# A change to a kernel

A Trainium2 kernel in Tile. Each change is traced through the code before it is run; then its result is given, and at the end why.

## The inputs

From the reference program:

~~~python
D_MODEL = 1024
BATCH = 1
SEQ = 1024
DEPTH = 1
DEC_BATCH = 8
DEC_SEQ = 8
PAST_LEN = 1024
PAGE_SIZE = 128
HEAD_DIM = 64
N_A = 4
N_B = 6
N_C = 6
W_A = N_A * HEAD_DIM
W_B = N_B * HEAD_DIM
W_C = N_C * HEAD_DIM
MIX = W_A + W_B + W_C
CHUNK = 128
Q_BLOCK = 128
D_FF = 256 * (-(-8 * D_MODEL // (3 * 256)))
N_IN = 2 * W_A + 3 * W_B + 3 * W_C + N_C
EPS = 1e-6
FORGET_BIAS = 2.0
NEG = -1e30
kernel_name = "hybrid_chunkmlp_stickbreak_fox_decode_step"
_drawn_inputs = setup_inputs
def setup_inputs(seed: int = 0) -> dict:
    key = jax.random.key(seed)
    ks = jax.random.split(key, 24)
    n_pages = PAST_LEN // PAGE_SIZE
    n_pool = (DEC_BATCH * n_pages * 5) // 4
    f32 = jnp.float32
    nrm = lambda k, s, sc=1.0: jax.random.normal(k, s, f32) * sc
    kv_shape_b = (DEPTH, n_pool, PAGE_SIZE, N_B, HEAD_DIM)
    kv_shape_c = (DEPTH, n_pool, PAGE_SIZE, N_C, HEAD_DIM)
    perm = jax.random.permutation(ks[7], n_pool)[:DEC_BATCH * n_pages]
    return {
        "x_prompt": nrm(ks[0], (BATCH, SEQ, D_MODEL)),
        "x_sample": nrm(ks[1], (DEC_BATCH, DEC_SEQ, D_MODEL)),
        "cache_sb_k": nrm(ks[2], kv_shape_b),
        "cache_sb_v": nrm(ks[3], kv_shape_b),
        "cache_fox_k": nrm(ks[4], kv_shape_c),
        "cache_fox_v": nrm(ks[5], kv_shape_c),
        "cache_fox_logf": jax.nn.log_sigmoid(FORGET_BIAS + nrm(ks[6], (DEPTH, n_pool, PAGE_SIZE, N_C))),
        "page_table": perm.reshape(DEC_BATCH, n_pages).astype(jnp.int32),
        "g_attn": 1.0 + nrm(ks[8], (DEPTH, D_MODEL), 0.02),
        "w_in": nrm(ks[9], (DEPTH, D_MODEL, N_IN), D_MODEL ** -0.5),
        "b_f": FORGET_BIAS + nrm(ks[10], (DEPTH, N_C), 0.1),
        "g_v": 1.0 + nrm(ks[11], (DEPTH, W_A), 0.02),
        "w_s": nrm(ks[12], (DEPTH, N_A, CHUNK, CHUNK), CHUNK ** -0.5),
        "b_s": 1.0 + nrm(ks[13], (DEPTH, N_A, CHUNK), 0.1),
        "g_mix": 1.0 + nrm(ks[14], (DEPTH, MIX), 0.02),
        "w_o": nrm(ks[15], (DEPTH, MIX, D_MODEL), MIX ** -0.5),
        "g_ffn": 1.0 + nrm(ks[16], (DEPTH, D_MODEL), 0.02),
        "w_ffn_in": nrm(ks[17], (DEPTH, D_MODEL, 2 * D_FF), D_MODEL ** -0.5),
        "w_ffn_out": nrm(ks[18], (DEPTH, D_FF, D_MODEL), D_FF ** -0.5),
        "g_final": 1.0 + nrm(ks[19], (D_MODEL,), 0.02),
    }
def setup_inputs(seed=0):
    import zlib
    import numpy as np
    out = dict(_drawn_inputs(seed))
    spreads = {}
    factors = {'g_attn': 2.897,
     'g_v': 7.867,
     'g_mix': 3.783,
     'g_ffn': 5.114,
     'g_final': 8.042,
     'b_f': 4.094}
    for name, (base, spread) in spreads.items():
        noise = np.random.default_rng([zlib.crc32(name.encode()), seed]).standard_normal(out[name].shape)
        drawn = base * np.exp(spread * noise) if base else spread * noise
        out[name] = __import__('jax').numpy.asarray(drawn.astype(out[name].dtype))
    for name, factor in factors.items():
        out[name] = (out[name] * factor).astype(out[name].dtype)
    return out
~~~

## The kernel

This version passes the check below. Parts that the changes do not touch are left out, as marked.

~~~python
from contextlib import ExitStack
import numpy as np
import concourse.bass as bass
import concourse.tile as tile
from concourse import mybir
from concourse.bass import ds
from concourse._compat import with_exitstack
F32 = mybir.dt.float32
F32R = mybir.dt.float32r
I32 = mybir.dt.int32
AF = mybir.ActivationFunctionType
OP = mybir.AluOpType
PSUM = bass.MemoryType.PSUM
DRAM = bass.MemoryType.DRAM
D = 1024
KT = 8
SP_ = 1024
NS = 64
NTOK = SP_ + NS
NTILE = 9
CHUNKS = ((0, 384), (384, 384), (768, 320))
DFF = 2816
NFF = DFF // 128
EPS = 1e-6
# ... lines 25 to 30 stand in the diff
LAG, XSB = 4, 2
CRB, OPB, WOB, WCI = 4, 9, 5, 0
SVL, KLA, VLA = 7, 1, 2
A_PV, A_TR = 5, 2
RING = {"at": 5, "at_s": 2, "at_g": 2, "vh": 4, "kt": 3, "kr": 3, "vr": 3, "sa_x": 3, "vo": 2, "zn": 2, "hl": 2,
        "k32": 2, "ko": 2, "vt": 1, "wraw": 2, "wsplit": 5, "pvt": 2, "sl": 2}
ORDER = (0, 2, 1)
FG = (0, 2, 4)
VD, VL = (1,), (1, 2)
NBANK = {"a": 3, "b": 5}
BANKS = {"pqk": "a", "ptok": "a", "kout": "a", "apv": "a", "sqk": "a", "satr": "a", "spv": "a", "prod": "a",
         "fgu": "a", "spread": "b", "fgt": "b", "aqk": "b", "atr": "b", "str": "b", "spick": "b", "gate": "b",
         "stat": "b", "fout": "b"}
C_ID, C_TRI, C_ONE, C_BT, C_SJ, C_PX, C_ROW, C_NSB, C_NFX, C_END, C_SEL = (
    0, 128, 256, 384, 448, 512, 576, 584, 840, 1096, 1096)
def make_consts():
    c = np.zeros((128, C_SEL + SP_), np.float32)
    i = np.arange(128)
    c[:, C_ID:C_ID + 128] = np.eye(128)
# ... lines 50 to 53 left out
    s2, t2 = np.arange(64) // 8, np.arange(64) % 8
    for sp in range(4):
        own = (2 * sp + i // 64)[:, None] == s2[None, :]
        c[:, C_NSB + sp * 64:C_NSB + sp * 64 + 64] = np.where(own & (t2[None, :] < t[:, None]), 0.0, -BIG)
        c[:, C_NFX + sp * 64:C_NFX + sp * 64 + 64] = np.where(own & (t2[None, :] <= t[:, None]), 0.0, BIG)
    c[:, C_ROW:C_ROW + 8] = (2 * (i % 16))[:, None]
    same = s2[:, None] == s2[None, :]
    c[:64, C_BT:C_BT + 64] = same & (t2[:, None] <= t2[None, :])
    c[:64, C_SJ:C_SJ + 64] = same
    c[:64, C_PX:C_PX + 64] = same & (t2[:, None] < t2[None, :])
    c[:16, C_SEL:] = i[:16, None] // 2 == np.arange(SP_)[None, :] // 128
    return c
def conduct(streams, first=False):
    live = [[g, float(total), 0.0] for g, total in streams]
    while live:
# ... lines 69 to 72 left out
        elif first:
# ... lines 74 to 77 left out
def tile_decode_step(ctx, tc, x_prompt, x_sample, cache_sb_k, cache_sb_v, cache_fox_k, cache_fox_v,
                     cache_fox_logf, page_table, g_attn, w_in, b_f, g_v, w_s, b_s, g_mix, w_o, g_ffn,
                     w_ffn_in, w_ffn_out, g_final, consts,
# ... lines 81 to 83 left out
    V, A, G, T, S = nc.vector, nc.scalar, nc.gpsimd, nc.tensor, nc.sync
    def f(ap):
        return ap.bitcast(F32)
    def pool(stack, name, bufs=1, space=None, side=None):
        kw = {} if space is None else {"space": space}
        if space is not DRAM:
            kw["reuse_waits"] = "tile"
        return stack.enter_context(tc.tile_pool(name=name, bufs=bufs, side=side, **kw))
    xp = x_prompt[0]
    xs_ = x_sample.rearrange("s t d -> (s t) d")
    def x_rows(i):
        return xp[i * 128:(i + 1) * 128, :] if i < 8 else xs_
    def rows(i):
        return 128 if i < 8 else 64
    def bcast(ap1, n, width, off=0):
        return bass.AP(tensor=ap1.tensor, offset=ap1.offset + off, ap=[[0, n], [1, width]])
    cst = pool(ctx, "cst")
    dr = pool(ctx, "dr", 1, DRAM)
    ct = cst.tile([128, C_NSB], F32, name="ct")
    ident = ct[:, C_ID:C_ID + 128]
    ga = cst.tile([128, 8], F32, name="ga")
    nhalf = cst.tile([128, 32], F32, name="nhalf")
    G.memset(nhalf, -0.5)
    small = pool(ctx, "small", 4)
    def rstd_of(dst, ss, width):
        n, w = ss.shape[0], ss.shape[1]
        V.tensor_scalar(ss, ss, 1.0 / width, EPS, op0=OP.mult, op1=OP.add)
        G.tensor_tensor(dst, ss, nhalf[0:n, 0:w], op=OP.pow)
    qs, ks = {}, {}
    for g in range(2):
        for p in range(3):
            qs[g, p] = dr.tile([2, 128, SP_], F32, name=f"qs{g}{p}")
            ks[g, p] = dr.tile([2, 128, SP_], F32, name=f"ks{g}{p}")
    vs = [dr.tile([SP_, 6, 128], F32, name=f"vs{g}") for g in range(2)]
    cat = [dr.tile([128, NTOK], F32, name=f"cat{k}") for k in range(8)]
    linv = dr.tile([6, SP_], F32, name="linv")
    fscr = dr.tile([6, SP_], F32, name="fscr")
    frow = dr.tile([6, 8, 2, SP_], F32, name="frow")
    zs = [dr.tile([6, NS, NS], F32, name=f"zs{g}") for g in range(2)]
# ... lines 123 to 128 stand in the diff
    ptc = cst.tile([64, 1], I32, name="ptc")
    bfb = cst.tile([128, 6], F32, name="bfb")
    fraw = cst.tile([128, 6, 9], F32, name="fraw")
    G.memset(fraw, 0.0)
    lf = cst.tile([128, 6, 9], F32, name="lf")
    Fp = cst.tile([128, 6, 8], F32, name="Fp")
    fref = cst.tile([48, 2], F32, name="fref")
    fq = cst.tile([128, 4], F32, name="fq")
    rr = fraw[:, 0:3]
    pkv = ExitStack()
    kv = pool(pkv, "kv")
    kn, vn, qn = {}, {}, {}
    for g in range(2):
        kn[g] = kv.tile([128, 3, 2, 64], F32R, name=f"kn{g}")
        qn[g] = kv.tile([128, 3, 2, 64], F32R, name=f"qn{g}")
        vn[g] = kv.tile([128, 2, 384], F32R, name=f"vn{g}")
        G.memset(f(vn[g][64:128]), 0.0)
    ps = pool(ctx, "ps", 1, PSUM)
    def bank(shape, use):
        return ps.tile(shape, F32, name=use, tag=BANKS[use], bufs=NBANK[BANKS[use]])
    pin = ExitStack()
    xpool = pool(pin, "xpool")
    xh = xpool.tile([128, KT, NTOK], F32R, name="xh")
    xl = xpool.tile([128, KT, NTOK], F32R, name="xl")
    x8 = xpool.tile([128, KT, 2 * NS], F32R, name="x8")
    def norm(xt, n, gb, pl):
        xs2 = pl.tile([128, D], F32, name="xs2", tag="xs2", bufs=XSB)
        ss = small.tile([128, 1], F32, name="ss")
        A.activation(xs2[0:n], xt[0:n], AF.Square, accum_out=ss[0:n])
        rs = small.tile([128, 1], F32, name="rs")
        rstd_of(rs[0:n], ss[0:n], D)
        if gb is None:
            V.tensor_scalar(xs2[0:n], xt[0:n], rs[0:n], None, op0=OP.mult)
        else:
            V.scalar_tensor_tensor(xs2[0:n], xt[0:n], rs[0:n], gb[0:n], op0=OP.mult, op1=OP.mult)
        return xs2
    def spread(xs2, n, i, hi, lo):
        for kk in range(2):
            pt = bank([128, 4, 128], "spread")
            for k in range(4):
                c = (kk * 4 + k) * 128
                T.transpose(pt[:, k, 0:n], xs2[0:n, c:c + 128], ident[0:n, 0:n])
            o = slice(i * 128, i * 128 + n)
            A.copy(hi[:, kk * 4:kk * 4 + 4, o], pt[:, :, 0:n])
            V.tensor_tensor(lo[:, kk * 4:kk * 4 + 4, o], pt[:, :, 0:n], f(hi[:, kk * 4:kk * 4 + 4, o]),
                            op=OP.subtract)
    wpool = pool(pin, "wpool")
    ev = pool(pin, "ev")
    class Win:
        def __init__(self, c0, w):
            self.c0, self.w, self.raw, self.hi, self.lo = c0, w, [], [], []
        def load(self):
            kp = len(self.raw)
            raw = wpool.tile([128, 2, 390], F32, name="wraw", bufs=RING["wraw"])
            S.dma_start(raw[:, :, 0:self.w], w_in[0, kp * 256:(kp + 1) * 256, self.c0:self.c0 + self.w].rearrange(
                "(k p) c -> p k c", p=128))
            self.raw.append(raw)
        def split(self):
            w, raw = self.w, self.raw[len(self.hi)]
            h = wpool.tile([128, 2, 390], F32R, name="wh", bufs=WB)
            l = wpool.tile([128, 2, 390], F32R, name="wl", bufs=WB)
            for k in range(2):
                gk = ga[:, len(self.hi) * 2 + k:len(self.hi) * 2 + k + 1]
                A.activation(h[:, k, 0:w], raw[:, k, 0:w], AF.Copy, scale=gk)
                V.scalar_tensor_tensor(l[:, k, 0:w], raw[:, k, 0:w], gk, f(h[:, k, 0:w]), op0=OP.mult, op1=OP.subtract)
            self.hi.append(h)
            self.lo.append(l)
        def start(self, n=4):
            while len(self.hi) < n:
                if len(self.raw) < 4:
                    self.load()
                self.split()
    def ahead(nxt):
        if nxt is None:
            return
        nxt.split()
        if len(nxt.raw) < 4:
            nxt.load()
    WB = RING["wsplit"]
    def proj_qk(win, g, is_k, nxt=None):
# ... lines 209 to 211 left out
        def rows_out(k32, t0, npr, p, ci):
            pt = bank([128, 4, 128], "kout")
            nb = npr // 128
            for b in range(nb):
                T.transpose(pt[:, b, :], k32[:, b * 128:b * 128 + 128], ident)
            ko = ev.tile([128, 3, 128], F32, name="ko", bufs=RING["ko"])
            A.copy(ko[:, 0:nb], pt[:, 0:nb])
            dst = (p_sb_k, p_fox_k)[g][0, 0, t0:t0 + npr, 2 * p:2 * p + 2, :]
            S.dma_start(dst.rearrange("(b p) h d -> p b (h d)", p=128), ko[:, 0:nb])
            if ci == 2:
                pt = bank([128, 4, 128], "kout")
                T.transpose(pt[0:64, 0, :], k32[:, 256:320], ident)
                ko = ev.tile([128, 3, 128], F32, name="ko", bufs=RING["ko"])
                V.tensor_copy(ko[0:64, 0], pt[0:64, 0])
                dst = (s_sb_k, s_fox_k)[g][0, :, :, 2 * p:2 * p + 2, :]
                S.dma_start(dst.rearrange("s t h d -> (s t) (h d)"), ko[0:64, 0])
        win.start()
        for p in range(3):
            cs = slice(p * 128, p * 128 + 128)
            for ci, (t0, n) in enumerate(CHUNKS):
                o = slice(t0, t0 + n)
                pm = bank([128, 512], "pqk")
                if p == 2 and ci == 0 and nxt:
                    nxt.load()
                    nxt.load()
                for k in range(KT):
                    wh, wl = win.hi[k // 2][:, k % 2, cs], win.lo[k // 2][:, k % 2, cs]
                    T.matmul(pm[:, 0:n], lhsT=wh, rhs=xh[:, k, o], start=k == 0, stop=False)
                    T.matmul(pm[:, 0:n], lhsT=wh, rhs=xl[:, k, o], start=False, stop=False)
                    T.matmul(pm[:, 0:n], lhsT=wl, rhs=xh[:, k, o], start=False, stop=k == KT - 1)
                    if p == 2 and ((ci == 2 and k % 2 and k < 7) or (ci == 1 and k == 7)):
                        ahead(nxt)
                    if k == 1 and post:
                        rows_out(*post.pop(0))
                    yield 3 * n / 2400
                hl = ev.tile([128, 2, 384], F32R, name="hl", bufs=RING["hl"])
                if is_k:
                    k32 = ev.tile([128, 390], F32, name="k32", bufs=RING["k32"])
                    A.copy(k32[:, 0:n], pm[:, 0:n])
                    V.tensor_copy(hl[:, 0, 0:n], k32[:, 0:n])
                    G.tensor_tensor(hl[:, 1, 0:n], k32[:, 0:n], f(hl[:, 0, 0:n]), op=OP.subtract)
                else:
                    A.activation(hl[:, 0, 0:n], pm[:, 0:n], AF.Copy, scale=sc)
                    V.scalar_tensor_tensor(hl[:, 1, 0:n], pm[:, 0:n], sc, f(hl[:, 0, 0:n]), op0=OP.mult,
                                           op1=OP.subtract)
                npr = min(n, SP_ - t0)
                S.dma_start(scr[g, p][:, :, t0:t0 + npr].rearrange("a p t -> p a t"), f(hl[:, :, 0:npr]))
                if ci == 2:
# ... lines 260 to 263 left out
                if is_k:
                    post.append((k32, t0, npr, p, ci))
        while post:
            rows_out(*post.pop(0))
    def join(pm, w):
        t = ev.tile([128, 390], F32, name="k32", bufs=RING["k32"])
        A.copy(t[0:64, 0:w], pm[64:128, 0:w])
        V.tensor_tensor(t[0:64, 0:w], pm[0:64, 0:w], t[0:64, 0:w], op=OP.add)
        return t
    def proj_tok(win, i, pm, nxt=None):
        n, w = rows(i), win.w
        o = slice(i * 128, i * 128 + n)
        if i == NTILE - 3 and nxt:
            nxt.load()
            nxt.load()
        for k in range(KT):
            wh, wl = win.hi[k // 2][:, k % 2, 0:w], win.lo[k // 2][:, k % 2, 0:w]
            if i < 8:
                T.matmul(pm[:, 0:w], lhsT=xh[:, k, o], rhs=wh, start=k == 0, stop=False)
                T.matmul(pm[:, 0:w], lhsT=xh[:, k, o], rhs=wl, start=False, stop=False)
                T.matmul(pm[:, 0:w], lhsT=xl[:, k, o], rhs=wh, start=False, stop=k == KT - 1)
            else:
                T.matmul(pm[:, 0:w], lhsT=x8[:, k], rhs=wh, start=k == 0, stop=False)
                T.matmul(pm[:, 0:w], lhsT=x8[:, k], rhs=wl, start=False, stop=k == KT - 1)
            if (i == NTILE - 1 and k % 2 and k < 7) or (i == NTILE - 2 and k == 7):
# ... lines 289 to 320 left out
        V.tensor_tensor(fraw, fraw, bfb.unsqueeze(2).to_broadcast([128, 6, 9]), op=OP.add)
        V.scalar_tensor_tensor(fw, fraw, -1.0, fraw, op0=OP.mult, op1=OP.min)
        A.activation(fe, fw, AF.Exp)
        V.tensor_scalar(fw, fe, 2.0, None, op0=OP.add)
        V.reciprocal(fw, fw)
        V.tensor_tensor(fe, fe, fw, op=OP.mult)
        V.tensor_tensor(f2, fe, fe, op=OP.mult)
# ... lines 328 to 331 left out
        V.scalar_tensor_tensor(fw, fw, 2.0, fe, op0=OP.add, op1=OP.mult)
        V.scalar_tensor_tensor(lf, fraw, 0.0, fw, op0=OP.min, op1=OP.subtract)
# ... lines 334 to 338 left out
        G.indirect_dma_start(out=lg, out_offset=None, in_=cache_fox_logf[0].rearrange("n p h -> n (p h)"),
                             in_offset=bass.IndirectOffsetOnAxis(ap=ptc[:, 0:1], axis=0))
        return lg
    def forget_sums(ev, lg):
# ... lines 343 to 354 left out
        pt = bank([128, 4, 128], "fgt")
        T.transpose(pt[0:48, 0, :], Fp.rearrange("p h i -> p (h i)"), ident)
        ft = ev.tile([128, 390], F32, name="k32", bufs=RING["k32"])[0:48, 0:128]
# ... lines 358 to 365 left out
        tt = ev.tile([64, 6], F32, name="tt")
# ... lines 367 to 373 left out
        V.tensor_tensor(fg, fg, px.unsqueeze(2).to_broadcast([64, 6, 128]), op=OP.add)
# ... lines 375 to 377 left out
        pt = bank([128, 4, 128], "fgt")
# ... lines 379 to 386 left out
        for t0 in range(0, SP_, 256):
# ... lines 388 to 396 left out
    def prompt_attention(g, pa, pc=None):
# ... lines 398 to 435 left out
        def qk(i):
# ... lines 437 to 443 left out
            if g:
                mn = state[i]["mn"] = small.tile([128, 2], F32, name="mn", bufs=6)
                hi, lo, kl = x["qq"][:, qsl], x["ql"][:, qsl], x["kf"]
            else:
                q, o = x["q", qb // 4], slice(qb % 4 * 128, qb % 4 * 128 + 128)
                hi, lo, kl = q[:, 0, o], q[:, 1, o], x["kk"]
            cks = chunks_of(n)
            state[i]["nc"] = len(cks)
            for ci, (c0, cw) in enumerate(cks):
# ... lines 453 to 456 left out
                if g:
                    z0 = SP_ - n + c0
                    V.tensor_tensor_reduce(st_[:, c0:c0 + w], pz[:, 0:w], cz[:, z0:z0 + w], 1.0,
                                           3.0e38 if ci == 0 else mn[:, 0:1], op0=OP.add, op1=OP.min,
                                           accum_out=mn[:, ci:ci + 1])
# ... lines 462 to 475 left out
        def soft(i):
# ... lines 477 to 479 left out
            if g:
                mn, nc_ = state[i]["mn"], state[i]["nc"]
                A.activation(gt[:, 0:n], st_[:, 0:n], AF.Exp, scale=-1.0, bias=mn[:, nc_ - 1:nc_],
                             accum_out=lsum[:, h, qb:qb + 1])
# ... lines 484 to 489 left out
        def tr(i):
# ... lines 491 to 493 left out
            for b0 in range(0, qb + 1, 4):
                m = min(4, qb + 1 - b0)
                pt = bank([128, 4, 128], "atr")
                for b in range(m):
                    T.transpose(pt[:, b, :], gt[:, (b0 + b) * 128:(b0 + b) * 128 + 128], ident)
                at = pa.tile([128, 4, 2, 128], F32R, name="at", bufs=RING["at"])
# ... lines 500 to 511 left out
        def out(i):
            h, qb = blocks[i]
            if g and qb == 7:
                pt = bank([128, 4, 128], "atr")
# ... lines 516 to 557 left out
        G.indirect_dma_start(out=dst, out_offset=None, in_=src[0].rearrange("n (b r) h d -> (n b) (r h d)", r=4),
                             in_offset=bass.IndirectOffsetOnAxis(ap=idx[:, hf, s:s + 1], axis=0))
    def sample_attention(sa):
        cks_, cvs_ = (cache_sb_k, cache_fox_k), (cache_sb_v, cache_fox_v)
        sos, kts, scs, gts, ats, vhs, krs, vrs, pzs, pvs, mns, dts = ({} for _ in range(12))
        def where_k(t):
            return 1 - t // 16, t // 4 % 4, t % 2, t // 2 % 2
        def k_load(t):
            g, sp, si, hf = where_k(t)
# ... lines 567 to 575 left out
        def build_q(u):
            g, sp = 1 - u // 4, u % 4
            qv = qz[:, 0:1200].rearrange("p (x c) -> p x c", c=400)
            for e in range(2):
                er = slice(e * 64, e * 64 + 64)
                for si in range(2):
                    src = f(qn[g][er, :, :, (2 * sp + si) * 8:(2 * sp + si) * 8 + 8])
# ... lines 583 to 610 left out
        def k_tr(t, p):
            if p == 0:
                kts[t] = []
            pt = bank([128, 4, 128], "str")
# ... lines 615 to 623 left out
        def begin(u):
            g, sp = 1 - u // 4, u % 4
            scs[u] = sa.tile([128, NTOK + 8], F32, name="sa_x", bufs=RING["sa_x"])
            if g == 0:
                gts[u] = sa.tile([128, NTOK + 8], F32, name="sa_x", bufs=RING["sa_x"])
# ... lines 629 to 639 left out
        def qk(t):
            g, sp, si, hf = where_k(t)
# ... lines 642 to 650 left out
            if si:
                pz = pzs.pop(t // 2).rearrange("q (r p) -> q r p", p=128)
                sc = by_row(scs[u])[:, hf * 4:hf * 4 + 4]
                if g:
                    mn = mns[u]
                    V.tensor_tensor_reduce(sc, pz, by_row(dts[u])[:, hf * 4:hf * 4 + 4], 1.0,
                                           mn[:, 0:1] if hf else 3.0e38, op0=OP.add, op1=OP.min,
                                           accum_out=mn[:, hf:hf + 1])
# ... lines 659 to 661 left out
        def qk_new(u):
# ... lines 663 to 665 left out
            if g:
                mn = mns[u]
                V.tensor_tensor_reduce(sc, z, dts.pop(u)[:, SP_:NTOK], 1.0, mn[:, 1:2], op0=OP.add, op1=OP.min,
                                       accum_out=mn[:, 2:3])
# ... lines 670 to 675 left out
        def soft(u):
            g = 1 - u // 4
            sc = scs[u]
            if g:
                l = small.tile([128, 2], F32, name="l", bufs=6)
                A.activation(sc[:, 0:NTOK], sc[:, 0:NTOK], AF.Exp, scale=-1.0, bias=mns.pop(u)[:, 2:3],
                             accum_out=l[:, 0:1])
# ... lines 683 to 689 left out
        def a_tr(u):
# ... lines 691 to 693 left out
            for b0 in (0, 4, 8):
                m = 4 if b0 < 8 else 1
                kk_ = 128 if b0 < 8 else 64
                pt = bank([128, 4, 128], "satr")
# ... lines 698 to 703 left out
        def v_load(t):
            g, sp, si, hf = where(t)
# ... lines 706 to 712 left out
        def value(t, j):
            g, sp, si, hf = where(t)
# ... lines 715 to 724 left out
        def value_out(t):
            g, sp, si, hf = where(t)
# ... lines 727 to 730 left out
        def value_pick(t, vo):
            g, sp, si, hf = where(t)
# ... lines 733 to 735 left out
            pt = bank([128, 4, 128], "spick")
# ... lines 737 to 739 left out
            for e in range(2):
                er = slice(e * 64, e * 64 + 64)
                dst = sos[g][er, :, s * 8:s * 8 + 8]
# ... lines 743 to 799 left out
    def proj_a(win, win2, nxt):
# ... lines 801 to 816 left out
        for i in range(NTILE):
# ... lines 818 to 827 left out
            src = pm if i < 8 else join(pm, 256)
# ... lines 829 to 831 left out
        for i in range(NTILE):
# ... lines 833 to 837 left out
            src = pm if i < 8 else join(pm, 256)
            va = ev.tile([128, 390], F32, name="k32", bufs=RING["k32"])
            A.activation(va[0:n, 0:256], src[0:n, 0:256], AF.Gelu_apprx_tanh)
            jk = gp.tile([128, 256], F32, name="jk", bufs=2)
            ss = small.tile([128, 1], F32, name="ss")
            A.activation(jk[0:n, 0:256], va[0:n, 0:256], AF.Square, accum_out=ss[0:n])
            rs = small.tile([128, 1], F32, name="rs")
# ... lines 845 to 854 left out
    def gates(gp):
# ... lines 856 to 862 left out
        G.affine_select(wsr, wsr, pattern=[[0, 4], [-1, 128]], compare_op=OP.is_ge, fill=0.0, base=0,
                        channel_multiplier=1)
        pt = bank([128, 4, 128], "gate")
        for g in range(4):
            T.transpose(pt[:, g, :], wsr[:, g, :], ident)
        wt = gp.tile([128, 4, 128], F32, name="wt")
        V.tensor_copy(wt, pt)
        wth = gp.tile([128, 4, 128], F32R, name="wth")
        wtl = gp.tile([128, 4, 128], F32R, name="wtl")
        A.copy(wth, wt)
        V.tensor_tensor(wtl, wt, f(wth), op=OP.subtract)
        bd = gp.tile([64, 4, 64], F32, name="bd")
        G.memset(bd, 0.0)
# ... lines 876 to 878 left out
    def gmlp(gp, bsc, bss, wth, wtl, bd):
        for g in range(4):
            pm = bank([128, 512], "gate")
# ... lines 882 to 886 left out
            V.scalar_tensor_tensor(ug, pm.rearrange("p (c d) -> p c d", d=64), bsc[:, g:g + 1], ug, op0=OP.add,
                                   op1=OP.mult)
            pm = bank([128, 512], "gate")
            T.matmul(pm[0:64, 0:64], lhsT=bd[:, g], rhs=vas[:, g * 64:g * 64 + 64], start=True, stop=True)
            ug = uu[0:64, 8, g * 64:g * 64 + 64]
            V.scalar_tensor_tensor(ug, pm[0:64, 0:64], bss[:, g:g + 1], ug, op0=OP.add, op1=OP.mult)
        at = gp.tile([128, 2, NTOK], F32, name="aT")
        for i in range(NTILE):
            n = rows(i)
            pt = bank([128, 4, 128], "gate")
            for b in range(2):
                T.transpose(pt[:, b, 0:n], uu[0:n, i, b * 128:b * 128 + 128], ident[0:n, 0:n])
            A.copy(at[:, :, i * 128:i * 128 + n], pt[:, 0:2, 0:n])
# ... lines 900 to 903 left out
    def prepare():
# ... lines 905 to 907 left out
        V.scalar_tensor_tensor(idx[:, 0], pgs, 32.0, ct[:, C_ROW:C_ROW + 8], op0=OP.mult, op1=OP.add)
        V.tensor_scalar(idx[:, 1], idx[:, 0], 1.0, None, op0=OP.add)
        S.dma_start(ptc, page_table.rearrange("s (j o) -> (s j) o", o=1))
        S.dma_start(bfb, bcast(b_f[0], 128, 6))
        s32 = gp.tile([128, D], F32, name="xt", bufs=3)
        S.dma_start(s32[0:16], consts[0:16, C_SEL:C_SEL + SP_])
        for t0, w in ((0, 768), (768, 256)):
            sr = ev.tile([128, 2, 384], F32R, name="hl", bufs=RING["hl"]).rearrange("p a c -> p (a c)")
            V.tensor_copy(sr[0:16, 0:w], s32[0:16, t0:t0 + w])
            S.dma_start(sel[:, t0:t0 + w], f(sr[0:16, 0:w]))
    def run(gen):
        while True:
# ... lines 920 to 923 left out
    with ExitStack() as st:
# ... lines 925 to 939 left out
    ppa = ExitStack()
    pa = pool(ppa, "pa", side="right")
# ... lines 942 to 955 left out
    def merge(mp, y):
        def stats(gi, i0, i1, sq, mp=mp):
            n = 128
            pss = bank([128, 512], "stat")
# ... lines 960 to 963 left out
            V.tensor_scalar(rv[0:n, i0:i1], pss[0:n, i0:i1], 1.0 / GRP[gi][2], EPS, op0=OP.mult, op1=OP.add)
            G.tensor_tensor(rr[0:n, gi, i0:i1], rv[0:n, i0:i1], nhalf[0:n, i0:i1], op=OP.pow)
        def operands(gi, t0, w, mp=mp, wd=384, crb=CRB, opb=OPB):
            k0, k1 = GRP[gi][0:2]
            m = min(w, SP_ - t0)
# ... lines 969 to 971 left out
            for k in range(k0, k1):
                cr = mp.tile([128, wd], F32, name="cr", bufs=crb)[:, 0:w]
                S.dma_start(cr, cat[k][:, t0:t0 + w])
                if gi == 2:
                    lr = mp.tile([128, wd], F32, name="lr", bufs=1)[:, 0:m]
                    for e in range(2):
                        S.dma_start(lr[e * 64:e * 64 + 64],
                                    linv[2 * (k - k0) + e, t0:t0 + m].unsqueeze(0).to_broadcast([64, m]))
                    V.tensor_tensor(cr[:, 0:m], cr[:, 0:m], lr, op=OP.mult)
                hi = mp.tile([128, wd], F32R, name="ch", bufs=opb)
                A.activation(hi[:, 0:w], cr, AF.Copy, scale=gm[:, k:k + 1])
                lo = None
                if m:
                    lo = mp.tile([128, wd], F32R, name="cl", bufs=opb)
                    V.scalar_tensor_tensor(lo[:, 0:m], cr[:, 0:m], gm[:, k:k + 1], f(hi[:, 0:m]), op0=OP.mult,
                                           op1=OP.subtract)
                if m < w:
                    V.scalar_tensor_tensor(hi[:, w:w + NS], cr[:, m:w], gm[:, k:k + 1], f(hi[:, m:w]), op0=OP.mult,
                                           op1=OP.subtract)
                his.append(hi)
                los.append(lo)
                if k == k0:
                    A.activation(sq, cr, AF.Square)
                else:
                    A.activation(cr, cr, AF.Square)
                    G.tensor_tensor(sq, sq, cr, op=OP.add)
            if m < w:
                G.tensor_copy(sqt[:, w:w + NS], sqt[:, m:w])
            return his, los, sqt
        def weights(gi, hf, mp=mp, wob=WOB):
            hs = slice(hf * 512, hf * 512 + 512)
            hi, lo = [], []
            for k in range(*GRP[gi][0:2]):
                raw = mp.tile([128, 512], F32, name="wor", bufs=2)
                S.dma_start(raw, w_o[0, k * 128:k * 128 + 128, hs])
                h_ = mp.tile([128, 512], F32R, name="woh", bufs=wob)
                l_ = mp.tile([128, 512], F32R, name="wol", bufs=wob)
                A.copy(h_, raw)
                V.tensor_tensor(l_, raw, f(h_), op=OP.subtract)
                hi.append(h_)
                lo.append(l_)
            return hi, lo
        def product(gi, i, hf, xs, ws, o, meanwhile=None):
            n, hs, m = 128, slice(hf * 512, hf * 512 + 512), len(xs[0])
            pm = bank([128, 512], "prod")
            for k in range(m):
                T.matmul(pm, lhsT=xs[0][k][:, o], rhs=ws[0][k], start=k == 0, stop=False)
                T.matmul(pm, lhsT=xs[0][k][:, o], rhs=ws[1][k], start=False, stop=i == 8 and k == m - 1)
                if i < 8:
# ... lines 1021 to 1027 stand in the diff
            t0, n = CHUNKS[ci]
            return min(n, (SP_ if gi == 1 else NTOK) - t0)
        def last(pl):
            hi, lo, sq = operands(1, SP_, NS, pl, 2 * NS, 2, 3)
            for hf in (0, 1):
                product(1, 8, hf, (hi, lo), weights(1, hf, pl, 2), slice(0, 128),
                        None if hf else lambda: stats(1, 8, 9, sq, pl))
        ends.append(last)
        xs = {}
        xs[ORDER[0], 0] = operands(ORDER[0], 0, width(ORDER[0], 0))
        ws = weights(ORDER[0], 0)
        for ci in (1, 2):
            xs[ORDER[0], ci] = operands(ORDER[0], CHUNKS[ci][0], width(ORDER[0], ci))
        yield AHEAD
        for j, gi in enumerate(ORDER):
            for hf in range(2):
                nxt = ORDER[j + 1] if hf and j < 2 else None
                for ci in range(3):
                    t0, w = CHUNKS[ci][0], width(gi, ci)
                    hi, lo, sq = xs[gi, ci]
                    def scales():
                        stats(gi, t0 // 128, min(t0 + w, SP_) // 128, sq)
                        if w == 320:
                            stats(gi, 8, 9, sq[:, 256:384])
# ... lines 1052 to 1058 stand in the diff
                            whole(i)
                    if nxt is not None:
                        while nxt == 2 and not done[1]:
                            yield 0.5
                        xs[nxt, ci] = operands(nxt, t0, width(nxt, ci))
                    if ci == WCI:
                        if hf == 0:
                            wn = weights(gi, 1)
                        elif nxt is not None:
                            wn = weights(nxt, 0)
                ws = wn
    done = [False, False]
    att = attend()
    conduct([(att, P_W2[0]), (proj_c(), P_W2[1])], True)
    pin.close()
    psa = ExitStack()
    sa = pool(psa, "sa")
    ppc = ExitStack()
    pcs.append(pool(ppc, "pc", side="right"))
    sam = sample_attention(sa)
# ... lines 1079 to 1090 stand in the diff
    mg = merge(mp, y)
    conduct([(sam, P_W3B[0]), (mg, P_W3B[1])], True)
# ... lines 1093 to 1138 stand in the diff
        dst = y_prompt[0, i * 128:i * 128 + 128] if i < 8 else y_sample.rearrange("s t d -> (s t) d")
# ... lines 1140 to 1149 stand in the diff
        if f0 == 2 * FCH:
            S.dma_start(gfin, bcast(g_final, 128, D))
# ... lines 1152 to 1203 stand in the diff
            o = slice(i * 128, i * 128 + 128)
            for hf in range(2):
                hs = slice(hf * 512, hf * 512 + 512)
                pm = bank([128, 512], "fout")
                for q in range(nf):
                    end = q == nf - 1
                    T.matmul(pm, lhsT=gh[q][:, o], rhs=wh2[q][:, hs], start=q == 0, stop=False)
# ... lines 1211 to 1222 stand in the diff
_KV = [((1, 1, 1024, 6, 64), "float32")] * 4 + [((1, 1, 1024, 6), "float32")]
_SKV = [((1, 8, 8, 6, 64), "float32")] * 4 + [((1, 8, 8, 6), "float32")]
_OUTS = [((1, 1024, 1024), "float32"), ((8, 8, 1024), "float32")] + _KV + _SKV + [((1, 8, 8, 256), "float32")]
def kernel(**inputs):
    import concourse.bacc as _bacc
    from concourse.bass_utils import run_bass_kernel_spmd as _run
    nc = _bacc.Bacc("TRN2", target_bir_lowering=False, num_devices=1)
    arrays, args = {}, []
    given = {name: np.ascontiguousarray(inputs[name]) for name in _INS}
    given["consts"] = make_consts()
    for name, a in given.items():
        arrays[f"in_{name}_dram"] = a
        args.append(nc.dram_tensor(f"in_{name}_dram", a.shape, mybir.dt.from_np(a.dtype), kind="ExternalInput").ap())
    for i, (shape, dtype) in enumerate(_OUTS):
        dt = mybir.dt.from_np(np.dtype(dtype))
        args.append(nc.dram_tensor(f"out_{i}_dram", shape, dt, kind="ExternalOutput").ap())
    with tile.TileContext(nc, **_TC) as tc:
        tile_decode_step(tc, *args)
    r = _run(nc, [arrays], core_ids=[0])
    return tuple(r.results[0][f"out_{i}_dram"] for i in range(len(_OUTS)))
~~~

## The check

Each version is built for the chip and then run in the instruction-level simulator with its race detector on. The run must end, and the outputs must be finite and agree with the reference within bounds. A version can fail by a data race, a semaphore race, a deadlock, NaN or inf, wrong values, a read of memory that it has not written, or a refusal by the build. The simulator fills memory that was never written with NaN and refuses most reads of bytes that still belong to an earlier tile. Tile gives a tile its slot at its first write; tiles of one tag take their slots in the order in which the code first writes them, while other ready work may be reordered; a deadlock over slots is found when the kernel is built.

## Change 1, to the kernel above

~~~diff
--- before.py
+++ after.py
@@ -25,6 +25,8 @@
 BIG = 1e30
 NPG = 80
 FCH = 2
+HT = NTOK // 2
+RAWB, WSB, FOB = 2, 8, 4
 _TC = {"schedule_with_timeline_sim": True}
 P_W2, P_W3A, P_W3B = (67, 108), (85, 120), (75, 100)
 AHEAD, FQ, PQ0 = 20, 42, 16
@@ -123,6 +125,8 @@
     sel = dr.tile([16, SP_], F32, name="sel")
     fsp = dr.tile([6, 8, SP_], F32, name="fsp")
     fsn = dr.tile([6, 64], F32, name="fsn")
+    gs = [dr.tile([128, NTOK], F32, name=f"gs{j}") for j in range(NFF)]
+    ysc = [dr.tile([128, D], F32, name=f"ysc{i}") for i in range(8)]
     gm = cst.tile([128, 8], F32, name="gm")
     pgs = cst.tile([128, 8], I32, name="pgs")
     idx = cst.tile([128, 2, 8], I32, name="idx")
@@ -1021,7 +1025,7 @@
                     T.matmul(pm, lhsT=xs[1][k][:, o], rhs=ws[0][k], start=False, stop=k == m - 1)
             if meanwhile is not None:
                 meanwhile()
-            V.scalar_tensor_tensor(y[0:n, i, hs], pm[0:n], rr[0:n, gi, i:i + 1], y[0:n, i, hs], op0=OP.mult,
+            V.scalar_tensor_tensor(y[i][0:n, hs], pm[0:n], rr[0:n, gi, i:i + 1], y[i][0:n, hs], op0=OP.mult,
                                    op1=OP.add)
             return (0.65 if i < 8 else 0.43) * m
         def width(gi, ci):
@@ -1052,7 +1056,7 @@
                     for i in range(t0 // 128, (t0 + w + 127) // 128):
                         c = i * 128 - t0
                         if j == 0 and hf == 0:
-                            S.dma_start(y[0:rows(i), i], x_rows(i))
+                            S.dma_start(y[i][0:rows(i)], x_rows(i))
                         yield product(gi, i, hf, (hi, lo), ws, slice(c, c + 128),
                                       scales if hf == 0 and c == 0 else None)
                         if j == 2 and hf and i < 8:
@@ -1079,12 +1083,14 @@
     conduct([(att, P_W3A[0]), (sam, P_W3A[1])], True)
     ppc.close()
     ppa.close()
-    ypool = pool(ctx, "ypool", side="right")
-    y = ypool.tile([128, NTILE, D], F32, name="y")
+    y8 = pool(ctx, "y8pool", side="right").tile([128, D], F32, name="y8")
+    pyy = ExitStack()
+    ypool = pool(pyy, "ypool", side="right")
+    y = [ypool.tile([128, D], F32, name=f"y{i}") for i in range(8)] + [y8]
     pmp = ExitStack()
     mp = pool(pmp, "mp", side="right")
     ends = []
-    G.memset(y[64:128, 8], 0.0)
+    G.memset(y8[64:128], 0.0)
     whole_ = []
     def whole(i):
         whole_.append(i)
@@ -1093,46 +1099,230 @@
     run(sam)
     psa.close()
     pkv.close()
-    fp = pool(ctx, "fp", side="left")
-    xh2 = fp.tile([128, KT, NTOK], F32R, name="xh2")
-    xl2 = fp.tile([128, KT, NTOK], F32R, name="xl2")
+    pfp = ExitStack()
+    fp = pool(pfp, "fp", side="left")
+    XH, XL = {}, {}
+    for th, dh in ((0, 0), (0, 1), (1, 1), (1, 0)):
+        XH[dh, th] = fp.tile([128, 4, HT], F32R, name=f"xh{dh}{th}")
+        XL[dh, th] = fp.tile([128, 4, HT], F32R, name=f"xl{dh}{th}")
     pxin = ExitStack()
     xin = pool(pxin, "xin2")
     gfb = xin.tile([128, D], F32, name="gfb")
     S.dma_start(gfb, bcast(g_ffn[0], 128, D))
     xn = []
+    def spread_halves(xs2, n, i):
+        for dh in range(2):
+            pt = bank([128, 4, 128], "spread")
+            for k in range(4):
+                c = (dh * 4 + k) * 128
+                T.transpose(pt[:, k, 0:n], xs2[0:n, c:c + 128], ident[0:n, 0:n])
+            t0 = i * 128
+            for th in range(2):
+                a, b = max(t0, th * HT), min(t0 + n, th * HT + HT)
+                if a < b:
+                    o, src = slice(a - th * HT, b - th * HT), pt[:, :, a - t0:b - t0]
+                    A.copy(XH[dh, th][:, :, o], src)
+                    V.tensor_tensor(XL[dh, th][:, :, o], src, f(XH[dh, th][:, :, o]), op=OP.subtract)
     def step(lag):
         if whole_:
             i = whole_.pop(0)
             if i == 8:
                 t = xin.tile([128, D], F32, name="xs2", tag="xs2", bufs=XSB)
-                A.copy(t[0:64], y[64:128, 8])
-                V.tensor_tensor(y[0:64, 8], y[0:64, 8], t[0:64], op=OP.add)
-                G.memset(y[64:128, 8], 0.0)
-            xn.append((i, norm(y[:, i], rows(i), gfb, xin)))
+                A.copy(t[0:64], y8[64:128])
+                V.tensor_tensor(y8[0:64], y8[0:64], t[0:64], op=OP.add)
+                G.memset(y8[64:128], 0.0)
+            xn.append((i, norm(y[i], rows(i), gfb, xin)))
+            if i < 8:
+                S.dma_start(ysc[i], y[i])
         if len(xn) > lag:
             i, x2 = xn.pop(0)
-            spread(x2, rows(i), i, xh2, xl2)
+            spread_halves(x2, rows(i), i)
     for _ in mg:
         step(LAG)
     ends[0](xin)
-    whole(8)
     pmp.close()
+    while xn:
+        step(0)
+    pyy.close()
     wfst = ExitStack()
     wf = pool(wfst, "wf", side="right")
+    raws, parts, sums, held, gts = {}, {}, {}, {}, {}
+    def wload(j):
+        raws[j] = []
+        for half in range(2):
+            c0 = half * DFF + j * 128
+            r = wf.tile([128, KT, 128], F32, name=f"raw{half}", bufs=RAWB)
+            S.dma_start(r, w_ffn_in[0, :, c0:c0 + 128].rearrange("(k p) c -> p k c", p=128))
+            raws[j].append(r)
+    def wsum(j):
+        ga_, up = raws[j]
+        g1, g2, u1, u2 = ga_[:, 0:4], ga_[:, 4:8], up[:, 0:4], up[:, 4:8]
+        s1, s2, s3, s4 = (wf.tile([128, 4, 128], F32, name=f"s{x}") for x in range(4))
+        G.tensor_tensor(s1, u1, u2, op=OP.add)
+        G.tensor_tensor(s2, s1, g1, op=OP.subtract)
+        G.tensor_tensor(s4, g2, s2, op=OP.subtract)
+        G.tensor_tensor(s3, g1, u1, op=OP.subtract)
+        sums[j] = {1: g1, 2: g2, 3: s4, 4: u2, 5: s1, 6: s2, 7: s3}
+    def split(j, q):
+        src = sums[j].pop(q)
+        x = wf.tile([128, 2, 4, 128], F32R, name="ws", bufs=WSB)
+        A.copy(x[:, 0], src)
+        V.tensor_tensor(x[:, 1], src, f(x[:, 0]), op=OP.subtract)
+        parts[j, q] = x
+    NP = ((0, HT // 2), (HT // 2, HT))
+    FIRST, SECOND = (1, 2, 3), (6, 5, 7, 4)
+    XB = {}
+    def product(j, q, c):
+        a, b = NP[c]
+        w, (hi, lo) = parts[j, q], XB[q]
+        pm = bank([128, 512], "fgu")
+        for k in range(4):
+            T.matmul(pm[:, 0:b - a], lhsT=w[:, 0, k], rhs=hi[:, k, a:b], start=k == 0, stop=False)
+            T.matmul(pm[:, 0:b - a], lhsT=w[:, 0, k], rhs=lo[:, k, a:b], start=False, stop=False)
+            T.matmul(pm[:, 0:b - a], lhsT=w[:, 1, k], rhs=hi[:, k, a:b], start=False, stop=k == 3)
+        return pm[:, 0:b - a]
+    def temp(name, bufs):
+        return wf.tile([128, HT // 2], F32, name=name, bufs=bufs)
+    def first(j, q, c):
+        pm = product(j, q, c)
+        a, b = NP[c]
+        if q == 1:
+            if c == 0:
+                gts[j, 0] = wf.tile([128, HT], F32, name="ga", bufs=2)
+            p = held[j, c, 1] = temp("p1", 4)
+            A.copy(p, pm)
+        elif q == 2:
+            o = gts[j, 0][:, a:b]
+            V.tensor_tensor(o, pm, held[j, c, 1], op=OP.add)
+            A.activation(o, o, AF.Silu)
+        else:
+            p = held[j, c, 3] = temp("p3", 4)
+            A.copy(p, pm)
+    def second(j, q, c):
+        pm = product(j, q, c)
+        a, b = NP[c]
+        if q == 6:
+            u = held[j, c, "u2"] = temp("u2", 2)
+            V.tensor_tensor(u, pm, held.pop((j, c, 1)), op=OP.add)
+        elif q == 5:
+            t = temp("t", 3)
+            V.tensor_tensor(t, pm, held[j, c, "u2"], op=OP.add)
+            if c == 0:
+                gts[j, 1] = wf.tile([128, HT], F32, name="gb", bufs=1)
+            o = gts[j, 1][:, a:b]
+            G.tensor_tensor(o, t, held.pop((j, c, 3)), op=OP.add)
+            A.activation(o, o, AF.Silu)
+            held[j, c, 5] = pm
+        elif q == 7:
+            u = held[j, c, "u3"] = temp("u3", 2)
+            V.tensor_tensor(u, pm, held.pop((j, c, "u2")), op=OP.add)
+            t = temp("t", 3)
+            V.tensor_tensor(t, held.pop((j, c, 5)), u, op=OP.add)
+            o = gts[j, 1][:, a:b]
+            G.tensor_tensor(o, o, t, op=OP.mult)
+            if c == 1:
+                S.dma_start(gs[j][:, HT:], gts.pop((j, 1)))
+        else:
+            t = temp("t", 3)
+            V.tensor_tensor(t, pm, held.pop((j, c, "u3")), op=OP.add)
+            o = gts[j, 0][:, a:b]
+            G.tensor_tensor(o, o, t, op=OP.mult)
+            if c == 1:
+                S.dma_start(gs[j][:, 0:HT], gts.pop((j, 0)))
+    XB[1], XB[2], XB[3] = ((XH[x], XL[x]) for x in ((0, 0), (1, 0), (1, 1)))
+    wload(0)
+    wload(1)
+    wsum(0)
+    for q in FIRST:
+        split(0, q)
+    for q in (1, 2):
+        for c in range(2):
+            first(0, q, c)
+    first(0, 3, 0)
+    whole(8)
+    while whole_ or xn:
+        step(0)
+    pxin.close()
+    ft = pool(pfp, "ft", side="left")
+    for q in (6, 5, 4):
+        XB[q] = (ft.tile([128, 4, HT], F32R, name=f"th{q}"), ft.tile([128, 4, HT], F32R, name=f"tl{q}"))
+    XB[7] = (XH[0, 1], XL[0, 1])
+    def token_sums(c):
+        a, b = NP[c]
+        o = slice(a, b)
+        def part(src, q):
+            A.copy(XB[q][0][:, :, o], src)
+            V.tensor_tensor(XB[q][1][:, :, o], src, f(XB[q][0][:, :, o]), op=OP.subtract)
+        def new():
+            return wf.tile([128, 4, HT // 2], F32, name="tt", tag="ws", bufs=WSB)
+        def less(dst, x, y_, sign, eng):
+            h, l = (f(v[:, :, o]) for v in x)
+            if sign > 0:
+                eng.tensor_tensor(dst, h, y_, op=OP.subtract)
+                eng.tensor_tensor(dst, dst, l, op=OP.add)
+            else:
+                eng.tensor_tensor(dst, y_, h, op=OP.subtract)
+                eng.tensor_tensor(dst, dst, l, op=OP.subtract)
+        x11, x21, x22, x12 = ((XH[x], XL[x]) for x in ((0, 0), (1, 0), (1, 1), (0, 1)))
+        b12, t1, t2, t4 = new(), new(), new(), new()
+        V.tensor_tensor(b12, f(x12[0][:, :, o]), f(x12[1][:, :, o]), op=OP.add)
+        less(t1, x11, b12, -1, V)
+        less(t2, x22, t1, 1, V)
+        part(t2, 6)
+        part(t1, 5)
+        less(t4, x21, t2, 1, V)
+        t3 = new()
+        less(t3, x22, b12, 1, G)
+        part(t3, 7)
+        part(t4, 4)
+    wsum(1)
+    for q in FIRST:
+        split(1, q)
+    token_sums(0)
+    first(0, 3, 1)
+    for q in SECOND:
+        split(0, q)
+    token_sums(1)
+    wload(2)
+    for j in range(NFF):
+        if j + 1 < NFF:
+            for q in FIRST:
+                for c in range(2):
+                    first(j + 1, q, c)
+            for q in SECOND:
+                split(j + 1, q)
+        if j + 2 < NFF:
+            wsum(j + 2)
+        for q in SECOND:
+            for c in range(2):
+                second(j, q, c)
+        del raws[j]
+        if j + 2 < NFF:
+            for q in FIRST:
+                split(j + 2, q)
+        if j + 3 < NFF:
+            wload(j + 3)
+    wfst.close()
+    pfp.close()
+    fo = pool(ctx, "fo", side="left")
+    ypool = pool(ctx, "ypool2", side="right")
+    y = [ypool.tile([128, D], F32, name=f"z{i}") for i in range(8)] + [y8]
+    for i in range(8):
+        S.dma_start(y[i], ysc[i])
+    gfin = fo.tile([128, D], F32, name="gfin")
     sums = {}
     def square(i, hf):
         n, hs = rows(i), slice(hf * 512, hf * 512 + 512)
-        jk = wf.tile([128, D], F32, name="fraw_", bufs=3)
+        jk = fo.tile([128, D], F32, name="jk", bufs=2)
         if i == 8:
-            A.copy(jk[0:n, 512:1024], y[64:128, i, hs])
-            V.tensor_tensor(y[0:n, i, hs], y[0:n, i, hs], jk[0:n, 512:1024], op=OP.add)
+            A.copy(jk[0:n, 512:1024], y[i][64:128, hs])
+            V.tensor_tensor(y[i][0:n, hs], y[i][0:n, hs], jk[0:n, 512:1024], op=OP.add)
         if hf == 0:
             sums[i] = small.tile([128, 2], F32, name="ss2")
-        A.activation(jk[0:n, 0:512], y[0:n, i, hs], AF.Square, scale=1.0 / 32, accum_out=sums[i][0:n, hf:hf + 1])
+        A.activation(jk[0:n, 0:512], y[i][0:n, hs], AF.Square, scale=1.0 / 32, accum_out=sums[i][0:n, hf:hf + 1])
     def final(i):
         n = rows(i)
-        yo = f(wf.tile([128, KT, 128], F32R, name=("fh", "fl")[i % 2], bufs=3)).rearrange("p k c -> p (k c)")
+        yo = fo.tile([128, D], F32, name="yo", bufs=4)
         ss, rs = sums.pop(i), small.tile([128, 1], F32, name="rs")
         V.tensor_scalar(ss[0:n, 0:1], ss[0:n, 0:1], ss[0:n, 1:2], EPS, op0=OP.add, op1=OP.add)
         G.tensor_tensor(rs[0:n], ss[0:n, 0:1], nhalf[0:n, 0:1], op=OP.pow)
@@ -1140,10 +1330,10 @@
         w = 512 if i == 7 else D
         for c in range(0, D, w):
             if i in FG:
-                A.activation(yo[0:n], y[0:n, i], AF.Copy, scale=rs[0:n])
+                A.activation(yo[0:n], y[i][0:n], AF.Copy, scale=rs[0:n])
                 G.tensor_tensor(yo[0:n], yo[0:n], gfin[0:n], op=OP.mult)
             else:
-                V.scalar_tensor_tensor(yo[0:n, c:c + w], y[0:n, i, c:c + w], rs[0:n], gfin[0:n, c:c + w], op0=OP.mult,
+                V.scalar_tensor_tensor(yo[0:n, c:c + w], y[i][0:n, c:c + w], rs[0:n], gfin[0:n, c:c + w], op0=OP.mult,
                                        op1=OP.mult)
             S.dma_start(dst[:, c:c + w], yo[0:n, c:c + w])
     for f0 in range(0, NFF, FCH):
@@ -1152,52 +1342,21 @@
         nf = min(FCH, NFF - f0)
         gh, gl, wh2, wl2 = [], [], [], []
         for ff in range(f0, f0 + nf):
-            ws_ = []
-            for half in range(2):
-                c0 = half * DFF + ff * 128
-                raw = wf.tile([128, KT, 128], F32, name="fraw_", bufs=3)
-                S.dma_start(raw, w_ffn_in[0, :, c0:c0 + 128].rearrange("(k p) c -> p k c", p=128))
-                h_ = wf.tile([128, KT, 128], F32R, name="fh", bufs=3)
-                l_ = wf.tile([128, KT, 128], F32R, name="fl", bufs=3)
-                A.copy(h_, raw)
-                V.tensor_tensor(l_, raw, f(h_), op=OP.subtract)
-                ws_.append((h_, l_))
-            g_h = wf.tile([128, NTOK + NS], F32R, name="g_h", bufs=FCH + 1)
-            g_l = wf.tile([128, SP_], F32R, name="g_l", bufs=FCH + 1)
-            for ci, (t0, n) in enumerate(CHUNKS):
-                if ff == 0 and ci:
-                    while whole_ or xn:
-                        step(0 if not whole_ else LAG)
-                o = slice(t0, t0 + n)
-                pp = []
-                for half in range(2):
-                    h_, l_ = ws_[half]
-                    pm = bank([128, 512], "fgu")
-                    for k in range(KT):
-                        T.matmul(pm[:, 0:n], lhsT=h_[:, k], rhs=xh2[:, k, o], start=k == 0, stop=False)
-                        T.matmul(pm[:, 0:n], lhsT=h_[:, k], rhs=xl2[:, k, o], start=False, stop=False)
-                        T.matmul(pm[:, 0:n], lhsT=l_[:, k], rhs=xh2[:, k, o], start=False, stop=k == KT - 1)
-                    pp.append(pm)
-                sl = wf.tile([128, 384], F32, name="sl", bufs=RING["sl"])
-                A.activation(sl[:, 0:n], pp[0][:, 0:n], AF.Silu)
-                V.tensor_tensor(sl[:, 0:n], pp[1][:, 0:n], sl[:, 0:n], op=OP.mult)
-                A.copy(g_h[:, o], sl[:, 0:n])
-                m = min(n, SP_ - t0)
-                G.tensor_tensor(g_l[:, t0:t0 + m], sl[:, 0:m], f(g_h[:, t0:t0 + m]), op=OP.subtract)
-                if m < n:
-                    G.tensor_tensor(g_h[:, NTOK:], sl[:, m:n], f(g_h[:, SP_:NTOK]), op=OP.subtract)
-            if ff == 0:
-                pxin.close()
-                wo = pool(ctx, "wo", side="left")
-                gfin = wo.tile([128, D], F32, name="gfin")
+            raw = fo.tile([128, D], F32, name="wor2", bufs=3)
+            S.dma_start(raw, w_ffn_out[0, ff * 128:ff * 128 + 128, :])
+            graw = fo.tile([128, NTOK], F32, name="gr", bufs=3)
+            S.dma_start(graw, gs[ff])
+            h_ = fo.tile([128, D], F32R, name="foh", bufs=FOB)
+            l_ = fo.tile([128, D], F32R, name="fol", bufs=FOB)
+            A.copy(h_, raw)
+            V.tensor_tensor(l_, raw, f(h_), op=OP.subtract)
+            g_h = fo.tile([128, NTOK + NS], F32R, name="g_h", bufs=FOB)
+            g_l = fo.tile([128, SP_], F32R, name="g_l", bufs=FOB)
+            A.copy(g_h[:, 0:NTOK], graw)
+            G.tensor_tensor(g_h[:, NTOK:], graw[:, SP_:], f(g_h[:, SP_:NTOK]), op=OP.subtract)
+            (V if ff % 2 else G).tensor_tensor(g_l, graw[:, 0:SP_], f(g_h[:, 0:SP_]), op=OP.subtract)
             gh.append(g_h)
             gl.append(g_l)
-            raw = wf.tile([128, D], F32, name="fraw_", bufs=3)
-            S.dma_start(raw, w_ffn_out[0, ff * 128:ff * 128 + 128, :])
-            h_ = wo.tile([128, D], F32R, name="foh", bufs=FCH)
-            l_ = wo.tile([128, D], F32R, name="fol", bufs=FCH)
-            A.copy(h_, raw)
-            V.tensor_tensor(l_, raw, f(h_), op=OP.subtract)
             wh2.append(h_)
             wl2.append(l_)
         for i in (8, 0, 1, 2, 3, 4, 5, 6, 7):
@@ -1211,12 +1370,11 @@
                     T.matmul(pm, lhsT=gh[q][:, o], rhs=wl2[q][:, hs], start=False, stop=i == 8 and end)
                     if i < 8:
                         T.matmul(pm, lhsT=gl[q][:, o], rhs=wh2[q][:, hs], start=False, stop=end)
-                V.tensor_tensor(y[:, i, hs], pm, y[:, i, hs], op=OP.add)
+                V.tensor_tensor(y[i][:, hs], pm, y[i][:, hs], op=OP.add)
                 if f0 + FCH >= NFF:
                     square(i, hf)
             if f0 + FCH >= NFF:
                 final(i)
-    wfst.close()
 _INS = ["x_prompt", "x_sample", "cache_sb_k", "cache_sb_v", "cache_fox_k", "cache_fox_v", "cache_fox_logf",
         "page_table", "g_attn", "w_in", "b_f", "g_v", "w_s", "b_s", "g_mix", "w_o", "g_ffn", "w_ffn_in",
         "w_ffn_out", "g_final"]
~~~

### Trace

**Step 1. The hunks.**
- Constants: `HT` = 544, `RAWB` 2, `WSB` 8, `FOB` 4.
- DRAM scratch: 22 `gs[j]` [128, 1088], 8 `ysc[i]` [128, 1024].
- `merge.product` and the residual load: `y[0:n, i, hs]` becomes `y[i][0:n, hs]`.
- `y` becomes eight tiles in `ypool` (stack `pyy`) plus `y8`.
- Large hunk: `XH/XL[dh, th]` [128, 4, 544]; spill to `ysc`; pool `wf` with tags `raw0/1`, `s0..s3`, `ws`, `ga`, `gb`, `p1`, `p3`, `u2`, `u3`, `t`; pool `ft`; seven products per `j` on PSUM tag "a" (3 banks); pools `fo`, `ypool2`.
- `final`: indexing of `y`.
- Output loop: reads `gs[ff]`, splits into `g_h`, `g_l` in `fo`.
- Last hunk: indexing; `wfst.close()` moved up.

**Step 2. Does the algebra give gate and up?** Weights A = [[g1, g2], [u1, u2]], tokens B = [[x11, x12], [x21, x22]]. `s1 = u1+u2`, `s2 = s1-g1`, `s4 = g2-s2`, `s3 = g1-u1`. `less` gives t1 = x12-x11, t2 = x22-t1, t3 = x22-x12, t4 = x21-t2. Gate, half 0: P1+P2. Gate, half 1: P1+P6+P5+P3. Up, half 1: P1+P6+P7+P5. Up, half 0: P1+P6+P7+u2·t4; the other terms cancel, leaving u1·x11+u2·x21. `gts[j, 1]` goes to `gs[j][:, HT:]`, `gts[j, 0]` to `[:, 0:HT]`. The identities hold.

**Step 3. Who writes the new names before the first read?** `spread_halves`: tile 4 covers tokens 512..639, giving half 0 columns 512:544 and half 1 columns 0:96; tile 8 fills half 1 columns 480:544. `first(0, 3, 0)` reads `XH[1, 1][:, k, 0:272]`, tokens 544..815, from tiles 4 to 6. `while xn: step(0)` pops one `whole_` entry, if there is one, and one `xn` entry per call, so tiles 0..7 are spread and spilled before `pyy.close()`. `first(0, 3, 1)` stands after `whole(8)`. `XB[7]` overwrites `XH[0, 1][:, :, o]` only after `b12` has read it. All 22 `gs` and 8 `ysc` are written before their reload.

**Step 4. Legal operands?** Each `V.tensor_tensor` has one PSUM input (`pm`, `held.pop((j, c, 5))` or `src`). The GpSimd lines take `t`, `p3`, `o`, `raw`, `XH/XL`, all SBUF; the Trainium skill, "PSUM — Partial Sum Buffer", bars GpSimd from PSUM and allows VectorE one PSUM tensor input. Each matmul writes 272 fp32 columns, inside one bank, with `start=k == 0` on its own tile.

**Step 5. PSUM tag "a", 3 banks.** `second` order: P6c0, P6c1 (freed by the `u2` add), P5c0 and P5c1 (held), P7c0 on the third bank. Its two adds free P7c0 and P5c0; P7c1 follows. Three suffice.

**Step 6. Small rings in the loop.** Trip j issues `first(j+1)` before `second(j)`: `p1` 2+2 of 4, `p3` 2+2 of 4, `ga` 2 of 2. `u2`, `u3` hold 2 of 2. `ws`: parts (j, SECOND) and (j+1, SECOND) make 8; `second(j)` frees four before `split(j+2, FIRST)` takes three. `wload(j+3)` needs the slot of `raws[j+1]`, last read by `split(j+1, 4)` earlier in the trip. `wsum(j+2)` stands after `split(j+1, SECOND)`, the last readers of the previous `s` tiles. Trips 0, 10 and 21 close.

**Step 7. The `s` tags in the prologue.** `wf = pool(wfst, "wf", side="right")` takes the default `bufs=1`, and `wf.tile([128, 4, 128], F32, name=f"s{x}")` names no `bufs`: one slot per tag. Code order:
- `wsum(0)`: s1(0), s2(0), s4(0), s3(0) take tags `s0`, `s1`, `s3`, `s2`.
- `split(0, 1..3)`: `ws` tiles 1 to 3; s4(0) is consumed.
- `wsum(1)`, then `split(1, 1..3)`: `ws` tiles 4 to 6.
- `token_sums(0)`: `ws` tiles 7 to 11.
- `for q in SECOND: split(0, q)`: `ws` tiles 12 (reads s2(0)), 13 (reads s1(0)), 14, 15.

Can `wsum(1)` get its slot? `G.tensor_tensor(s1, u1, u2, op=OP.add)` for j = 1 needs slot `s0`, which s1(0) holds until `split(0, 5)` has read it into `ws` tile 13. Tiles of one tag are first written in code order, so tile 13 comes after tile 6. Tile 6 is first written by `A.copy(x[:, 0], src)` in `split(1, 3)`, with `sums[1][3]` = s4(1). s4(1) = g2 - s2(1), and s2(1) = s1(1) - g1. The chain: s1(1) waits for tile 13, tile 13 for tile 6, tile 6 for s4(1), s4(1) for s1(1). Slot `s1` closes a second cycle through tile 12. No reordering of other work opens either, since s1(0) has no way to be released except through tile 13.

**Step 8. `ws` count at `token_sums(1)`, had step 7 been passed.** Live are tiles 4 to 6 and 12 to 15, one slot free. `first(1, FIRST)` depends on nothing in `token_sums(1)` and may move ahead, freeing three; four slots carry `b12`, `t1`, `t2`, `t4`, and `t3` follows the release of `t1`. This place would hold.

**Step 9. SBUF at the peak, bytes per partition.** `fp` 8 × 8704 = 69632; `ft` 6 × 8704 = 52224. `wf`: raw 16384, `s` 8192, `ws` 8 × 4352 = 34816, `ga`+`gb` 6528, fifteen temps × 1088 = 16320; sum 82240. `y8` 4096. Printed `cst` tiles at 32-byte padding 3392; printed `small` tags 768. Total 212352. The Trainium skill, "SBUF — State Buffer", gives about 208 KiB usable: about 500 bytes remain. Further `cst` or `small` tiles may lie in lines left out; on the printed lines it fits.

**Step 10. Output phase.** `fo`: `FOB` 4 against two live tiles per group; `g_h[:, NTOK:]` keeps the low part of the sample tokens for `o` = 1024:1152; `y8[64:128]` is zeroed in `step`. About 114 KiB plus 36 KiB of `y`, well inside the limit.

**Step 11. Weighing.** The cycle of step 7 rests on printed lines only and holds on every schedule; a deadlock over slots is found when the kernel is built, so nothing is simulated. A space refusal is possible given the margin of about 500 bytes, but the printed lines do not show it. Rounding of the seven-product form is never reached. The forecast is a slot deadlock at build, between tags `s0` and `ws`.

Verdict before the run: it deadlocks (chance of passing: 9 in 100).

### Result

The version deadlocked.

~~~text
DeadlockException: Deadlock detected!
Tile raw1_10421 (needed by I-10422, InstDMACopy from kernel.py::1155) is waiting for a slot of tag 'raw1' (without tag= or offset=, a tile's tag is its name) of pool 'wf' (bufs=2); all of that tag's slots are held by raw1_10197, raw1_10201.
Tile s0_10331 (needed by I-10335, InstTensorTensor from kernel.py::1161) is waiting for a slot of tag 's0' (without tag= or offset=, a tile's tag is its name) of pool 'wf' (bufs=1); all of that tag's slots are held by s0_10203.
Tile s2_10333 (needed by I-10338, InstTensorTensor from kernel.py::1164) is waiting for a slot of tag 's2' (without tag= or offset=, a tile's tag is its name) of pool 'wf' (bufs=1); all of that tag's slots are held by s2_10205.
Tile raw0_10678 (needed by I-10679, InstDMACopy from kernel.py::1155) is waiting for a slot of tag 'raw0' (without tag= or offset=, a tile's tag is its name) of pool 'wf' (bufs=2); all of that tag's slots are held by raw0_10199, raw0_10419.
If the tiles on a line above must be live at the same time, raise bufs= for their tag or give some of them another tag.
  line 1397, in kernel: with tile.TileContext(nc, **_TC) as tc:
~~~

## Trying a fix

Step 7 found it. `s0_10331` and `s2_10333` are `wsum(1)`'s `s1` and `s3`, blocked by `s0_10203` and `s2_10205` of `wsum(0)`. `raw1_10421` is `wload(2)`, `raw0_10678` `wload(3)`; both follow. `wsum(1)` must come after the `SECOND` splits of block 0.

~~~diff
--- before.py
+++ after.py
@@ -1276,7 +1276,4 @@
         part(t3, 7)
         part(t4, 4)
-    wsum(1)
-    for q in FIRST:
-        split(1, q)
     token_sums(0)
     first(0, 3, 1)
@@ -1284,4 +1281,7 @@
         split(0, q)
     token_sums(1)
+    wsum(1)
+    for q in FIRST:
+        split(1, q)
     wload(2)
     for j in range(NFF):
~~~

All `s` tiles of block 0 now have their last readers before `wsum(1)`, and tag `ws` keeps code order: four `SECOND` parts beside at most four live token temporaries, then four plus three parts at loop entry, as in every later trip. `wload(2)` gets block 0's raw slots. No byte is added. The risks are the space margin of step 9, about 500 bytes, which left-out tiles may exceed, and the rounding of the seven-product form. Chance of passing: 80 in 100.

The patched version passed the check.

The pass confirms the order, and that space and rounding hold; it was not run on a chip. The patch cures the fault; block 1's sums and splits lose their early place. "`wsum(1)` must come after the `SECOND` splits" is too strong: `split(0, 4)` reads no `s` tile, and moving only `split(1, q)` would break the cycle. "As in every later trip" is false for trip 21, entered with four parts.

## Why change 1 failed

The rule that decides the case is Tile's, stated with the check: tiles of one tag are first written in code order. With the default `bufs=1` of pool `wf` for each `s` tag, the reader of one of block 0's sums may then not stand, in tag `ws`, behind a split that depends on block 1's sum of the same `s` tag. The kernel before the change had no `wsum`, so no such pair of tags was bound this way.

On a chip. The build stops while the instructions are being ordered, so no program exists and nothing reaches a chip.

The trace in hindsight. Step 7 decided the verdict, and its cycle is the one that the run bore out. The total of step 9, 212352, stands for the printed lines; it left `cst` and `small` tiles in left-out lines open, and the patched version was built without a refusal over space. One number in step 10 is false: "About 114 KiB". With `gfin`, the `fo` tiles make 121600 bytes, 118.75 KiB; with 36 KiB of `y` that is still well inside the limit, so the conclusion of that step stands. Two sentences of step 4 say too much. Not each `V.tensor_tensor` has a PSUM input, since those of `split`, `less`, `part` and `b12` read SBUF alone; and 272 columns holds for the seven products only, since the matmuls of the output loop write 512, which still fill just one bank. No operand is illegal for that, so the conclusion of step 4 stands. The place of step 8 was not tested: in the patched version the splits of `FIRST` for block 1 come after `token_sums(1)`. The rounding that step 11 left unreached passed the check in the patched version.

To carry over. When a hand-written prologue allocates the next trip's tile of a one-slot tag before the last readers of the current tile, number the tiles those readers write in their own tag and check that none stands in code order behind a tile that depends on the new allocation.
